# A change to a kernel

A Trainium2 kernel in Tile for eight cores. Each change is traced through the code before it is run; then its result is given, and at the end why.

## The inputs

From the reference program:

~~~python
D_MODEL = 1024
BATCH = 1
SEQ = 2048
DEPTH = 1
EPS = 1e-6
NEG_INF = -1e30
ATTN_HEADS = 8
ATTN_KV_HEADS = 2
ATTN_HEAD_DIM = 64
ATTN_WIDTH = ATTN_HEADS * ATTN_HEAD_DIM
ATTN_KV_WIDTH = ATTN_KV_HEADS * ATTN_HEAD_DIM
WINDOW = 128
BLOCK = 128
NUM_BUCKETS = 32
MAX_DISTANCE = 128
GLA_HEADS = 4
GLA_KEY_DIM = 64
GLA_VALUE_DIM = 128
GLA_KEY_WIDTH = GLA_HEADS * GLA_KEY_DIM
GLA_WIDTH = GLA_HEADS * GLA_VALUE_DIM
GLA_GATE_RANK = 16
GLA_GATE_NORMALIZER = 16.0
GLA_CHUNK = 64
MIX_WIDTH = ATTN_WIDTH + GLA_WIDTH
SPLIT_SIZES = (ATTN_WIDTH, ATTN_KV_WIDTH, ATTN_KV_WIDTH, ATTN_WIDTH,
               GLA_KEY_WIDTH, GLA_KEY_WIDTH, GLA_WIDTH, GLA_WIDTH, GLA_GATE_RANK)
N_IN = sum(SPLIT_SIZES)
kernel_name = "hybrid_swa_sink_gla_parallel_heads"
_drawn_inputs = setup_float32
def setup_float32(seed: int = 0) -> dict:
    key = jax.random.key(0)
    ks = jax.random.split(key, 11)
    nrm = jax.random.normal
    return {
        "x": nrm(ks[0], (BATCH, SEQ, D_MODEL), jnp.float32),
        "norm_gain": 1.0 + 0.01 * nrm(ks[1], (DEPTH, D_MODEL), jnp.float32),
        "w_in": nrm(ks[2], (DEPTH, D_MODEL, N_IN), jnp.float32) * D_MODEL ** -0.5,
        "w_gate_up": nrm(ks[3], (DEPTH, GLA_GATE_RANK, GLA_KEY_WIDTH), jnp.float32) * GLA_GATE_RANK ** -0.5,
        "b_gate": 0.1 * nrm(ks[4], (DEPTH, GLA_KEY_WIDTH), jnp.float32),
        "rel_bias": 0.1 * nrm(ks[5], (NUM_BUCKETS, ATTN_HEADS), jnp.float32),
        "sinks": 0.5 * nrm(ks[6], (DEPTH, ATTN_HEADS), jnp.float32),
        "gla_norm_gain": 1.0 + 0.01 * nrm(ks[7], (DEPTH, GLA_VALUE_DIM), jnp.float32),
        "w_out": nrm(ks[8], (DEPTH, MIX_WIDTH, D_MODEL), jnp.float32) * MIX_WIDTH ** -0.5,
        "final_norm_gain": 1.0 + 0.01 * nrm(ks[9], (D_MODEL,), jnp.float32),
    }
def setup_float32(seed=0):
    import zlib
    import numpy as np
    out = dict(_drawn_inputs(seed))
    spreads = {}
    factors = {'norm_gain': 6.528,
     'b_gate': 3.321,
     'rel_bias': 8.0,
     'sinks': 8.0,
     'gla_norm_gain': 8.0,
     'final_norm_gain': 5.703}
    for name, (base, spread) in spreads.items():
        noise = np.random.default_rng([zlib.crc32(name.encode()), seed]).standard_normal(out[name].shape)
        drawn = base * np.exp(spread * noise) if base else spread * noise
        out[name] = __import__('jax').numpy.asarray(drawn.astype(out[name].dtype))
    for name, factor in factors.items():
        out[name] = (out[name] * factor).astype(out[name].dtype)
    return out
def setup_inputs():
    return {k: jnp.asarray(v).astype(jnp.bfloat16) for k, v in setup_float32(0).items()}
~~~

## The kernel

This version passes the check below.

~~~python
import contextlib
import math
import ml_dtypes
import numpy as np
import concourse.bass as bass
import concourse.tile as tile
from concourse import mybir
from concourse.kernels.custom_comms.operand import DstId, remote_transfer
from concourse.libnrt import PhysicalAddress, logical_to_physical_core_id
from concourse.kernels.custom_comms.operand import get_peer_info
BF = mybir.dt.bfloat16
F32 = mybir.dt.float32
AF = mybir.ActivationFunctionType
OP = mybir.AluOpType
AX = mybir.AxisListType
EPS = 1e-6
NEG = -1e30
POOL = mybir.EngineType.Pool
SP = mybir.EngineType.SP
NR = 8
def input_shard_spec():
    return {"x": (None, ("core_a", "core_b", "hbm"), None)}
def _buckets():
    d = np.arange(128)
    nf = np.maximum(d, 1).astype(np.float32)
    large = 16 + (np.log(nf / np.float32(16)) / np.float32(math.log(8.0)) * np.float32(16)).astype(np.int32)
    return np.where(d < 16, d, np.minimum(large, 31))
def _onehot():
    t = np.zeros((33, 384), np.float32)
    t[32, :] = NEG
    b = _buckets()
    for u in range(127, 255):
        t[b[u - 127], u] = 1.0
        t[32, u] = 0.0
    return t.astype(ml_dtypes.bfloat16)
def _pidtab():
    t = np.zeros((NR, 80), np.float32)
    for r in range(NR):
        m = np.zeros((NR, NR), np.float32)
        for a in range(NR):
            for b in range(NR):
                if a < b < r:
                    m[a, b] = 1.0
        t[r, :64] = m.reshape(-1)
        t[r, 64:72] = np.where(np.arange(NR) < r, 0.0, NEG)
        t[r, 72] = NEG if r == 0 else 0.0
    return t
def _chip(arm):
    rank = arm.logical % NR
    base = arm.logical - rank
    return rank, [
        PhysicalAddress.from_phys(logical_to_physical_core_id(base + r, arm.node_id_4, trn_type="TRN2"), arm.pa.node_id)
        for r in range(NR)
    ]
def _reach(a, b):
    m = get_peer_info(a, b).peer_dma_mask
    return [e for e in range(16) if m >> e & 1]
def _bits(es):
    return sum(1 << e for e in es)
def _spread(me, targets, each):
    got, taken = {}, set()
    for t in sorted(targets, key=lambda t: (len(_reach(me, t)), t.pnc)):
        free = [e for e in _reach(me, t) if e not in taken][:each]
        assert len(free) == each, (me, t, free)
        taken.update(free)
        got[t.pnc] = _bits(free)
    return got
def kernel(tc, ins, outs):
    nc = tc.nc
    x = ins["x"]
    w_in = ins["w_in"][0]
    w_out = ins["w_out"][0]
    out = outs[0]
    V_, A_, T_, G_, S_ = nc.vector, nc.scalar, nc.tensor, nc.gpsimd, nc.sync
    ENG = mybir.EngineType
    hot_d = nc.inline_tensor(_onehot(), name="onehot_c")
    pid_d = nc.inline_tensor(_pidtab(), name="pid_c")
    vb_d = nc.dram_tensor("vbias", [8, 384], BF, kind="Internal")
    with (
        tc.sbuf_pool(name="sb", bufs=1) as sb,
        tc.sbuf_pool(name="wk", bufs=2) as wk,
        tc.psum_pool(name="ps", bufs=8) as ps,
        contextlib.ExitStack() as order,
    ):
        order.enter_context(tc.manual_schedule(engines={ENG.PE, ENG.Activation, ENG.DVE, ENG.Pool, ENG.SP}))
        def bank(name):
            return ps.tile([128, 512], F32, name=name, tag="bank")
        def bankb(name):
            return ps.tile([128, 1024], BF, name=name, tag="bank")
        def t_(shape, dt, name):
            return sb.tile(shape, dt, name=name)
        xs = t_([128, 2, 1024], BF, "xs")
        xr = x[0].rearrange("(t p) d -> p t d", p=128)
        for t in range(2):
            S_.dma_start(out=xs[:, t], in_=xr[:, t])
        wv = w_in.rearrange("(k p) c -> p k c", p=128)
        def wload(tile_, a, b, eng=S_):
            eng.dma_start(out=tile_, in_=wv[:, :, a:b])
        ALL = t_([128, 2, 8, 1024], BF, "ALL")
        OUT = [ALL[:, t, 0] for t in range(2)]
        wz = t_([128, 512], BF, "wz")
        V_.memset(wz[:], 0.0)
        one1 = t_([128, 1], F32, "one1")
        V_.memset(one1[:], 1.0)
        G = t_([128, 8, 260], BF, "G")
        relb = t_([64, 8], BF, "relb")
        V_.memset(relb[:], 1.0)
        rT = t_([32, 256], BF, "rT")
        V_.memset(rT[:], 1.0)
        V_.memset(G[:], 0.0)
        gain8 = t_([8, 128], BF, "gain8")
        A_.dma_start(out=gain8[:], in_=ins["norm_gain"][0].rearrange("(k p) -> k p", p=128))
        junk1 = t_([128, 1], F32, "junk1")
        A_.activation(junk1[:], one1[:], AF.Softplus)
        ident = t_([128, 128], BF, "ident")
        G_.memset(ident[:], 1.0)
        G_.affine_select(out=ident[:], in_=ident[:], pattern=[[1, 128]], compare_op=OP.is_equal, fill=0.0, base=0, channel_multiplier=-1)
        flip = t_([128, 128], BF, "flip")
        G_.memset(flip[:], 1.0)
        G_.affine_select(out=flip[:], in_=flip[:], pattern=[[1, 128]], compare_op=OP.is_equal, fill=0.0, base=-127, channel_multiplier=1)
        pid = G_.partition_id()
        pidt = t_([128, 80], F32, "pidt")
        nhalf = t_([128, 4], F32, "nhalf")
        G_.memset(nhalf[:], -0.5)
        onesf = t_([128, 128], F32, "onesf")
        G_.memset(onesf[:], 1.0)
        reset = t_([128, 4, 128], F32, "reset")
        G_.memset(reset[:], 1.0)
        G_.memset(reset[:, :, 0:1], 0.0)
        Wkvr = t_([128, 8, 272], BF, "Wkvr")
        wload(Wkvr[:, :, 256:272], 2816, 2832)
        for hk in range(2):
            S_.dma_start(out=Wkvr[:, hk * 4 : hk * 4 + 4, 0:256], in_=wv[:, hk * 4 : hk * 4 + 4, 512:768])
        wgu = t_([32, 256], BF, "wgu")
        S_.dma_start(out=wgu[0:16], in_=ins["w_gate_up"][0])
        S_.dma_start(out=wgu[16:17], in_=ins["b_gate"][0:1, :])
        Wkg = t_([128, 8, 256], BF, "Wkg")
        wload(Wkg[:], 1536, 1792)
        Wvg = t_([128, 8, 512], BF, "Wvg")
        wload(Wvg[:], 1792, 2304)
        hT = t_([128, 8, 256], BF, "hT")
        ss = t_([128, 2], F32, "ss")
        wz_ps = bank("wz_ps")
        for _ in range(5):
            T_.matmul(wz_ps[:], lhsT=wz[:, 0:128], rhs=wz[:], start=True, stop=True)
        gainT = t_([128, 8], F32, "gainT")
        V_.tensor_tensor_reduce(OUT[0], xs[:, 0], xs[:, 0], 1.0, 0.0, OP.mult, OP.add, ss[:, 0:1])
        sm_ps = bankb("sm_ps")
        T_.transpose(sm_ps[:, 0:8], gain8[:], ident[0:8, 0:8])
        V_.tensor_copy(gainT[:], sm_ps[:, 0:8])
        A_.dma_start(out=relb[0:32], in_=ins["rel_bias"][:, :])
        hot = t_([33, 384], BF, "hot")
        A_.dma_start(out=hot[:], in_=hot_d[:])
        A_.activation(OUT[1], xs[:, 1], AF.Square, accum_out=ss[:, 1:2])
        for t in range(2):
            tps = [bankb("tp")] * 2 if t == 0 else [bankb("tp"), bankb("tp")]
            for k in range(8):
                T_.transpose(tps[k // 4][:, k * 128 : k * 128 + 128], xs[:, t, k * 128 : k * 128 + 128], ident[:])
            for hk in range(2 - t):
                ks = slice(hk * 4, hk * 4 + 4)
                V_.tensor_tensor(hT[:, ks, t * 128 : t * 128 + 128], tps[hk][:].rearrange("p (k c) -> p k c", k=8)[:, ks], gainT[:, ks].unsqueeze(2).to_broadcast([128, 4, 128]), OP.mult)
        for k in range(4, 8):
            A_.activation(hT[:, k, 128:256], tps[1][:, k * 128 : k * 128 + 128], AF.Copy, scale=gainT[:, k : k + 1])
        sinkb = t_([128, 8], BF, "sinkb")
        A_.dma_start(out=sinkb[:], in_=ins["sinks"][0:1, :].to_broadcast([128, 8]))
        ggain = t_([128, 1], BF, "ggain")
        A_.dma_start(out=ggain[:], in_=ins["gla_norm_gain"][0].rearrange("(p o) -> p o", o=1))
        rr = t_([128, 2], F32, "rr")
        G_.tensor_scalar(rr[:], ss[:], 1.0 / 1024, EPS, OP.mult, OP.add)
        c1 = t_([128, 2], F32, "c1")
        c2 = t_([128, 2], F32, "c2")
        G_.tensor_scalar(c1[:], rr[:], 4.0 / 128, None, OP.mult)
        G_.tensor_scalar(c2[:], rr[:], 4.0 * EPS, None, OP.mult)
        G_.tensor_tensor(rr[:], rr[:], nhalf[:, 0:2], OP.pow)
        G_.dma_start(out=pidt[:], in_=pid_d[bass.ds(pid, 1), :].to_broadcast([128, 80]))
        dg = t_([128, 2, 128], F32, "dg")
        for t in range(2):
            V_.tensor_scalar(dg[:, t], ident[:], rr[:, t : t + 1], None, OP.mult)
        rrh = t_([128, 2], F32, "rrh")
        V_.tensor_scalar(rrh[:], rr[:], 0.5, None, OP.mult)
        Wqa = t_([128, 8, 512], BF, "Wqa")
        wload(Wqa[:], 0, 512)
        def projT(o, wcols):
            for k in range(8):
                T_.matmul(o, lhsT=wcols(k), rhs=hT[:, k], start=k == 0, stop=k == 7)
        def projN(o, t, wcols):
            for k in range(8):
                T_.matmul(o, lhsT=hT[:, k, t * 128 : t * 128 + 128], rhs=wcols(k), start=k == 0, stop=k == 7)
        KT = t_([128, 3, 2, 128], BF, "KT")
        V = t_([128, 3, 128], BF, "V")
        mine = t_([128, 260], BF, "mine")
        with tc.collective(
            replica_groups=[list(range(NR))],
            shared_outs=[G[:], KT[:, 2], V[:, 2], ALL[:, :, 1:8]],
            sems=7,
        ) as cc:
            s_halo, s_state, s_done, *s_q = cc.sems
            vr_ps = bank("vr_ps")
            vr = vr_ps[:, 0:288].rearrange("p (t c) -> p t c", t=2)
            for t in range(2):
                projN(vr[:, t], t, lambda k: Wkvr[:, k, 128:272])
            ka_ps = bank("ka_ps")
            projT(ka_ps[:, 0:256], lambda k: Wkvr[:, k, 0:128])
            rN = t_([128, 2, 16], BF, "rN")
            for t in range(2):
                V_.tensor_scalar(rN[:, t], vr[:, t, 128:144], rr[:, t : t + 1], None, OP.mult)
            rB_ps = bank("rB_ps")
            T_.matmul(rB_ps[:, 0:256], lhsT=onesf[:], rhs=dg[:].rearrange("p a b -> p (a b)"), start=True, stop=True)
            rB = t_([128, 256], F32, "rB")
            A_.copy(rB[:], rB_ps[:, 0:256])
            rB8 = t_([128, 256], F32, "rB8")
            A_.mul(rB8[:], rB_ps[:, 0:256], 0.125)
            rB2 = rB[:].unsqueeze(1).to_broadcast([128, 2, 256])
            V0 = t_([128, 2, 128], BF, "V0")
            for t in range(2):
                A_.activation(V0[:, t], vr[:, t, 0:128], AF.Copy, scale=rr[:, t : t + 1])
            rT_ps = bankb("rT_ps")
            for t in range(2):
                T_.transpose(rT_ps[0:16, t * 128 : t * 128 + 128], rN[:, t], ident[:])
            V_.tensor_copy(rT[0:16], rT_ps[0:16, 0:256])
            vb_ps = bank("vb_ps")
            T_.matmul(vb_ps[0:8, 0:384], lhsT=relb[0:33, :], rhs=hot[:], start=True, stop=True)
            g_ps = bank("g_ps")
            for p in range(2):
                T_.matmul(g_ps[:, p * 256 : p * 256 + 256], lhsT=wgu[0:17, p * 128 : p * 128 + 128], rhs=rT[0:17], start=True, stop=True)
            vb = t_([8, 384], BF, "vb")
            V_.tensor_copy(vb[:], vb_ps[0:8, 0:384])
            S_.dma_start(out=vb_d[:, :], in_=vb[:])
            Wqg = t_([128, 8, 256], BF, "Wqg")
            wload(Wqg[:], 1280, 1536)
            bias1 = t_([128, 8, 256], BF, "bias1")
            S_.dma_start(out=bias1[:], in_=bass.AP(vb_d[:, :].tensor, 0, [[1, 128], [384, 8], [1, 256]]))
            kg_ps = bank("kg_ps")
            projT(kg_ps[:, 0:256], lambda k: Wkg[:, k, 0:128])
            projT(kg_ps[:, 256:512], lambda k: Wkg[:, k, 128:256])
            ga = t_([128, 512], F32, "ga")
            A_.activation(ga[:], g_ps[:], AF.Softplus, scale=-1.0)
            A_.activation(junk1[:], one1[:], AF.Exp)
            B = t_([128, 4, 128], F32, "B")
            V_.tensor_tensor_scan(B[:].rearrange("p a b -> p (a b)"), reset[:].rearrange("p a b -> p (a b)"), ga[:], 0.0, OP.mult, OP.subtract)
            E1 = t_([128, 4, 128], F32, "E1")
            V_.tensor_tensor(E1[:], B[:], B[:, :, 63:64].to_broadcast([128, 4, 128]), OP.subtract)
            sc = t_([128, 3, 4], F32, "sc")
            V_.tensor_copy(sc[:, 0], B[:, :, 127])
            V_.tensor_copy(sc[:, 1], E1[:, :, 127])
            V_.tensor_copy(sc[:, 2], B[:, :, 63])
            fkm = t_([128, 512], BF, "fkm")
            A_.activation(fkm[:], E1[:].rearrange("p a b -> p (a b)"), AF.Exp, scale=-1.0 / 16)
            dc = t_([128, 3, 4], F32, "dc")
            A_.activation(dc[:], sc[:], AF.Exp, scale=1.0 / 16)
            fqm = t_([128, 2, 256], F32, "fqm")
            A_.activation(fqm[:].rearrange("p a b -> p (a b)"), E1[:].rearrange("p a b -> p (a b)"), AF.Exp, scale=1.0 / 16)
            kgT = t_([128, 512], BF, "kgT")
            V_.tensor_tensor(kgT[:].rearrange("p (a b) -> p a b", a=2), kg_ps[:].rearrange("p (a b) -> p a b", a=2), rB2, OP.mult)
            kmT = t_([128, 512], BF, "kmT")
            V_.tensor_tensor(kmT[:], kgT[:], fkm[:], OP.mult)
            for g in range(2):
                kin = slice(g * 64, g * 64 + 64)
                for h in range(2):
                    V_.scalar_tensor_tensor(KT[h * 64 : h * 64 + 64, 0:2, g], ka_ps[kin, 255::-1].rearrange("p (b c) -> p b c", b=2), 0.125, rB[kin, 255::-1].rearrange("p (b c) -> p b c", b=2), OP.mult, OP.mult)
            Vf_ps = bank("Vf_ps")
            T_.matmul(Vf_ps[:, 0:256], lhsT=flip[:], rhs=V0[:].rearrange("p a b -> p (a b)"), start=True, stop=True)
            for t in range(2):
                A_.copy(V[:, 1 - t], Vf_ps[:, t * 128 : t * 128 + 128])
            Bv = B[:].rearrange("p (a t) b -> p a t b", a=2)
            Lt = t_([128, 2], F32, "Lt")
            V_.tensor_tensor(Lt[:], Bv[:, :, 0, 127], Bv[:, :, 1, 127], OP.add)
            V_.tensor_copy(mine[:, 256:258], Lt[:])
            V_.tensor_tensor(mine[:, 258:260], Lt[:], mine[:, 256:258], OP.subtract)
            for arm in tc.SwitchCoreId([POOL], n=256):
                rank, pas = _chip(arm)
                to = pas[(rank + 1) % NR]
                e = _reach(arm.pa, to)[-8:]
                cc.remote_dma_fused([
                    remote_transfer(dst_ids=[DstId(rid=to.rid, pnc=to.pnc)], dma_engine_mask=_bits(e[:4]), remote_sem=s_halo.sem, src=KT[:, 0], dst=KT[:, 2]),
                    remote_transfer(dst_ids=[DstId(rid=to.rid, pnc=to.pnc)], dma_engine_mask=_bits(e[4:]), remote_sem=s_halo.sem, src=V[:, 0], dst=V[:, 2]),
                ])
            cc.wait_inc(s_halo, 8, acquire=[KT[:, 2], V[:, 2]])
            bias0 = t_([128, 8, 256], BF, "bias0")
            biases = [bias0, bias1]
            qT = t_([128, 4, 256], BF, "qT")
            sink = t_([128, 2, 2, 2], F32, "sink")
            V_.tensor_copy(sink[:], sinkb[:].rearrange("p (g i s) -> p g s i", g=2, i=2))
            AT_ps = {}
            ess = [t_([128, 2, 2, 2], F32, f"es{t}") for t in range(2)]
            dens = [t_([128, 2, 2, 2], F32, f"den{t}") for t in range(2)]
            Ps, sc_ps = {}, {}
            def scores(t, g):
                banks = [bank("s_ps") for _ in range(2)]
                for i in range(2):
                    for s in range(2):
                        gs = slice(s * 64, s * 64 + 64)
                        T_.matmul(banks[s][:, i * 256 : i * 256 + 256], lhsT=qT[gs, g * 2 + i, t * 128 : t * 128 + 128], rhs=KT[gs, 1 - t : 3 - t, g], start=True, stop=True)
                sc_ps[t, g] = banks
            SB, MX, NM = {}, {}, {}
            def biased(t, g, parts):
                if (t, g) not in MX:
                    MX[t, g] = t_([128, 2, 2], F32, f"mx{t}{g}")
                    SB[t, g] = wk.tile([128, 2, 2, 256], F32, name="sB")
                for s in parts:
                    for i in range(2):
                        V_.tensor_tensor_reduce(SB[t, g][:, s, i], sc_ps[t, g][s][:, i * 256 : i * 256 + 256], biases[t][:, g * 4 + i * 2 + s], 1.0, sink[:, g, s, i : i + 1], OP.add, OP.max, MX[t, g][:, s, i : i + 1])
            def negmax(t, g):
                nm = NM[t, g] = t_([128, 2, 2], F32, f"nm{t}{g}")
                V_.tensor_scalar(nm[:], MX[t, g][:], -1.0, None, OP.mult)
                V_.tensor_tensor(ess[t][:, g], nm[:], sink[:, g], OP.add)
                return nm[:, 0]
            def exps(t, g, parts):
                if (t, g) not in Ps:
                    Ps[t, g] = wk.tile([128, 2, 2, 256], BF, name="P")
                for s in parts:
                    for i in range(2):
                        A_.activation(Ps[t, g][:, s, i], SB[t, g][:, s, i], AF.Exp, bias=NM[t, g][:, s, i : i + 1], accum_out=dens[t][:, g, s, i : i + 1])
                if 1 in parts:
                    es = ess[t][:, g]
                    A_.activation(es, es, AF.Exp)
            def normaliser(t):
                den = dens[t]
                V_.tensor_tensor(den[:], den[:], ess[t][:], OP.add)
                V_.reciprocal(den[:], den[:])
                V_.tensor_scalar(den[:], den[:], rrh[:, t : t + 1], None, OP.mult)
            PTs, PTps = {}, {}
            def ptrans(t, g):
                P = Ps[t, g]
                PT_ps = bankb("PT_ps")
                for s in range(2):
                    for i in range(2):
                        for kb in range(2):
                            o = kb * 512 + (i * 2 + s) * 128
                            T_.transpose(PT_ps[:, o : o + 128], P[:, s, i, kb * 128 : kb * 128 + 128], ident[:])
                PTps[t, g] = PT_ps
            def ptevac(t, g):
                PT_ps = PTps[t, g]
                PT = wk.tile([128, 2, 4, 128], BF, name="PT")
                PTf = PT[:].rearrange("p a b c -> p (a b c)")
                if (t, g) in ((1, 0), (0, 1)):
                    A_.copy(PTf, PT_ps[:])
                else:
                    V_.tensor_copy(PTf, PT_ps[:])
                PTs[t, g] = PT
            def pv(t):
                AT_ps[t] = bank("AT_ps")
                for g in range(2):
                    for h in range(4):
                        for kb in range(2):
                            T_.matmul(AT_ps[t][:, (g * 4 + h) * 64 : (g * 4 + h) * 64 + 64], lhsT=PTs[t, g][:, kb, h], rhs=V[:, 1 - t + kb, g * 64 : g * 64 + 64], start=kb == 0, stop=kb == 1)
            def zproj(t, W):
                z_ps = bank("z_ps")
                projN(z_ps[:], t, lambda k: W[:, k])
                return z_ps
            def ztanh(t, z_ps):
                th = wk.tile([128, 512], F32, name="th")
                A_.activation(th[:], z_ps[:], AF.Tanh, scale=rrh[:, t : t + 1])
                return z_ps, th
            def zsilu(t, z, name):
                z_ps, th = z
                zs = t_([128, 512], BF, f"{name}{t}")
                V_.scalar_tensor_tensor(zs[:], th[:], 1.0, z_ps[:], OP.add, OP.mult)
                return zs
            def zscale(t, zs):
                zc = t_([128, 512], F32, f"zc{t}")
                for g in range(2):
                    c = slice(g * 256, g * 256 + 256)
                    (G_ if g == 0 else V_).tensor_tensor(zc[:, c].rearrange("p (i s d) -> p i s d", i=2, s=2), zs[:, c].rearrange("p (i s d) -> p i s d", i=2, s=2), dens[t][:, g].rearrange("p s i -> p i s").unsqueeze(3).to_broadcast([128, 2, 2, 64]), OP.mult)
                return zc
            def mixattn(t, zc):
                mixN = wk.tile([128, 512], BF, name="mixN")
                V_.tensor_tensor(mixN[:], AT_ps[t][:], zc[:], OP.mult)
                return mixN
            def transp4(src):
                m_ps = bankb("m_ps")
                for j in range(4):
                    T_.transpose(m_ps[:, j * 128 : j * 128 + 128], src[:, j * 128 : j * 128 + 128], ident[:])
                return m_ps
            def mevac(m_ps, scale, name):
                m = t_([128, 4, 128], BF, name)
                if scale is None:
                    A_.copy(m[:].rearrange("p a b -> p (a b)"), m_ps[:, 0:512])
                else:
                    A_.activation(m[:].rearrange("p a b -> p (a b)"), m_ps[:, 0:512], AF.Copy, scale=scale)
                return m
            qps = [bank("q_ps0"), bank("q_ps1")]
            def qproj(j):
                projT(qps[j // 2][:, j % 2 * 256 : j % 2 * 256 + 256], lambda k: Wqa[:, k, j * 128 : j * 128 + 128])
            def qevac(jj):
                V_.tensor_tensor(qT[:, jj * 2 : jj * 2 + 2], qps[jj][:].rearrange("p (a b) -> p a b", a=2), rB2, OP.mult)
            def dcb(kind, t):
                return dc[:, kind].rearrange("p (a t) -> p a t", t=2)[:, :, t].unsqueeze(2).to_broadcast([128, 2, 128])
            def pv2(ap):
                return ap.rearrange("p (a b) -> p a b", a=2)
            ATm = [t_([128, 512], BF, f"ATm{t}") for t in range(2)]
            vg = [t_([128, 512], BF, f"vg{t}") for t in range(2)]
            def vgproj(t):
                vg_ps = bank("vg_ps")
                projN(vg_ps[:], t, lambda k: Wvg[:, k])
                A_.activation(vg[t][:], vg_ps[:], AF.Copy, scale=rr[:, t : t + 1])
            def chunk(t):
                U_ps = bank("U_ps")
                for h in range(4):
                    p, s = h // 2, h % 2
                    T_.matmul(U_ps[s * 64 : s * 64 + 64, p * 128 : p * 128 + 128], lhsT=ke[:, p * 2 + t, s * 64 : s * 64 + 64], rhs=vg[t][:, h * 128 : h * 128 + 128], start=True, stop=True)
                return U_ps
            vgproj(0)
            ke_ps = bankb("ke_ps")
            for a in range(4):
                T_.transpose(ke_ps[:, a * 128 : a * 128 + 128], kmT[:, a * 128 : a * 128 + 128], ident[:])
            ke = t_([128, 4, 128], BF, "ke")
            V_.tensor_copy(ke[:].rearrange("p a b -> p (a b)"), ke_ps[:, 0:512])
            Wza = t_([128, 8, 512], BF, "Wza")
            V_.tensor_copy(Wza[:, 0, 0:2], ke[:, 0, 0:2])
            S_.dma_start(out=Wza[:, 0:4], in_=wv[:, 0:4, 768:1280])
            vgproj(1)
            U_ps = chunk(0)
            U0 = t_([128, 256], F32, "U0")
            V_.tensor_tensor(pv2(U0[:]), pv2(U_ps[:, 0:256]), dcb(1, 0), OP.mult)
            U2 = t_([128, 256], F32, "U2")
            V_.tensor_tensor(pv2(U2[:]), pv2(U0[:]), dcb(0, 1), OP.mult)
            qproj(0)
            U_ps = chunk(1)
            for p in range(2):
                c = slice(p * 128, p * 128 + 128)
                V_.scalar_tensor_tensor(mine[:, c], U_ps[:, c], dc[:, 1, p * 2 + 1 : p * 2 + 2], U2[:, c], OP.mult, OP.add)
            V_.tensor_copy(Wza[:, 4, 0:2], mine[:, 0:2])
            S_.dma_start(out=Wza[:, 4:8], in_=wv[:, 4:8, 768:1280])
            Wzg = t_([128, 8, 512], BF, "Wzg")
            V_.tensor_copy(Wzg[:, 0, 0:2], mine[:, 0:2])
            wload(Wzg[:], 2304, 2816)
            qproj(1)
            qproj(2)
            qproj(3)
            qevac(0)
            qevac(1)
            G_.tensor_tensor(fqm[:], fqm[:], rB8[:].unsqueeze(1).to_broadcast([128, 2, 256]), OP.mult)
            for arm in tc.SwitchCoreId([POOL], n=256):
                rank, pas = _chip(arm)
                others = [pas[r] for r in range(NR) if r != rank]
                masks = _spread(arm.pa, others, 2)
                cc.remote_dma_fused([
                    remote_transfer(dst_ids=[DstId(rid=o.rid, pnc=o.pnc)], dma_engine_mask=masks[o.pnc], remote_sem=s_state.sem, src=mine[:], dst=G[:, rank])
                    for o in others
                ])
            cc.wait_inc(s_state, 14, acquire=[G[:]], expected_ns=4500)
            G_.tensor_copy(bias0[:, :, 0:128], bias1[:, :, 0:128])
            G_.tensor_tensor(bias0[:, :, 128:256], bias1[:, :, 128:256], pidt[:, 72:73].unsqueeze(2).to_broadcast([128, 8, 128]), OP.add)
            gg = t_([128, 1], F32, "gg")
            V_.tensor_copy(gg[:], ggain[:])
            Sb = []
            lw = t_([128, 2, 8, 8], F32, "lw")
            Lr = t_([128, 2, 8], F32, "Lr")
            lws = t_([128, 2, 8], F32, "lws")
            wts = t_([128, 2, 8], F32, "wts")
            def incoming_weights():
                G_.tensor_tensor(Lr[:].rearrange("p a r -> p r a"), G[:, :, 256:258], G[:, :, 258:260], OP.add)
                for p in range(2):
                    G_.tensor_tensor(lw[:, p], pidt[:, 0:64].rearrange("p (a b) -> p a b", a=8), Lr[:, p].unsqueeze(1).to_broadcast([128, 8, 8]), OP.mult)
                V_.tensor_reduce(lws[:].rearrange("p a b -> p (a b)"), lw[:].rearrange("p a b c -> p (a b) c"), axis=AX.X, op=OP.add)
                G_.tensor_tensor(lws[:], lws[:], pidt[:, 64:72].unsqueeze(1).to_broadcast([128, 2, 8]), OP.add)
            def incoming_exp():
                A_.activation(wts[:], lws[:], AF.Exp, scale=1.0 / 16)
            wd = t_([128, 2, 7, 128], BF, "wd")
            def incoming_diag():
                for p in range(2):
                    G_.tensor_tensor(wd[:, p], ident[:].unsqueeze(1).to_broadcast([128, 7, 128]), wts[:, p, 0:7].unsqueeze(2).to_broadcast([128, 7, 128]), OP.mult)
            S1 = t_([128, 256], F32, "S1")
            def incoming_sum():
                S0_ps = bank("S0_ps")
                for p in range(2):
                    c = slice(p * 128, p * 128 + 128)
                    for r in range(7):
                        T_.matmul(S0_ps[:, c], lhsT=wd[:, p, r], rhs=G[:, r, c], start=r == 0, stop=r == 6)
                return S0_ps
            def incoming_state(S0_ps):
                V_.tensor_tensor(pv2(S1[:]), pv2(S0_ps[:, 0:256]), dcb(0, 0), OP.mult)
                V_.tensor_tensor(S1[:], S1[:], U0[:], OP.add)
                Sb.extend([t_([128, 256], BF, f"Sb{t}") for t in range(2)])
                V_.tensor_tensor(pv2(Sb[1][:]), pv2(S1[:]), dcb(2, 1), OP.mult)
                V_.tensor_tensor(pv2(Sb[0][:]), pv2(S0_ps[:, 0:256]), dcb(2, 0), OP.mult)
            def gla_o(t):
                o_ps = [bank("o_ps0"), bank("o_ps1")]
                for h in range(4):
                    p, s = h // 2, h % 2
                    hv = slice(h * 128, h * 128 + 128)
                    T_.matmul(o_ps[s][:, p * 128 : p * 128 + 128], lhsT=ATm[t][:, hv], rhs=vg[t][:, hv], start=p == 0, stop=False)
                for h in range(4):
                    p, s = h // 2, h % 2
                    gs = slice(s * 64, s * 64 + 64)
                    c = slice((p * 2 + t) * 128, (p * 2 + t) * 128 + 128)
                    pc = slice(p * 128, p * 128 + 128)
                    T_.matmul(o_ps[s][:, pc], lhsT=qmT[gs, c], rhs=Sb[t][gs, pc], start=False, stop=p == 1)
                return o_ps
            def gla_squares(t, o_ps):
                oss = t_([128, 4], F32, f"oss{t}")
                for h in range(4):
                    osq = wk.tile([128, 128], BF, name="osq")
                    A_.activation(osq[:], o_ps[h % 2][:, (h // 2) * 128 : (h // 2) * 128 + 128], AF.Square, accum_out=oss[:, h : h + 1])
                return oss
            def gla_rms(t, oss):
                V_.tensor_scalar(oss[:], oss[:], c1[:, t : t + 1], c2[:, t : t + 1], OP.mult, OP.add)
                G_.tensor_tensor(oss[:], oss[:], nhalf[:], OP.pow)
            def gla_og(t, o_ps):
                og = wk.tile([128, 512], F32, name="og")
                zv = zgs[t][:].rearrange("p (a s b) -> p s a b", a=2, s=2)
                for s in range(2):
                    V_.tensor_tensor(og[:].rearrange("p (a s b) -> p s a b", a=2, s=2)[:, s], pv2(o_ps[s][:, 0:256]), zv[:, s], OP.mult)
                return og
            def gla_gate(og, oss):
                gl = wk.tile([128, 512], BF, name="gl")
                for h in range(4):
                    hv = slice(h * 128, h * 128 + 128)
                    V_.tensor_scalar(gl[:, hv], og[:, hv], oss[:, h : h + 1], None, OP.mult)
                return gl
            yh_ps = {}
            pairm = t_([128, 2, 64], F32, "pairm")
            G_.memset(pairm[:], 1.0 / 1024)
            G_.affine_select(out=pairm[:, 0], in_=pairm[:, 0], pattern=[[1, 64]], compare_op=OP.is_equal, fill=0.0, base=0, channel_multiplier=-1)
            G_.affine_select(out=pairm[:, 1], in_=pairm[:, 1], pattern=[[1, 64]], compare_op=OP.is_equal, fill=0.0, base=64, channel_multiplier=-1)
            G_.tensor_tensor(pairm[:, 0], pairm[:, 0], pairm[:, 1], OP.add)
            G_.tensor_copy(pairm[:, 1], pairm[:, 0])
            def half_part(t, hh, m, k0, first, last, ks=range(4)):
                if first:
                    yh_ps[t, hh] = bank(f"yh_ps{hh}")
                hs = slice(hh * 64, hh * 64 + 64)
                def both(lhsT, rhs, start, stop):
                    for n in range(2):
                        T_.matmul(yh_ps[t, hh][n * 64 : n * 64 + 64, :], lhsT=lhsT, rhs=rhs[:, n * 512 : n * 512 + 512], start=start, stop=stop)
                if first and (t, hh) != (1, 1):
                    both(ident[:, hs], xs[:, t], True, False)
                    first = False
                for k in ks:
                    both(m[:, k, hs], Wo[:, k0 + k], first and k == 0, last and k == 3)
            def half_residual(t, hh):
                ysum = sb.tile([128, 512], F32, name="ysum")
                V_.tensor_tensor(ysum[:], yh_ps[t, hh][:], xh[:], OP.add)
                yh_ps[t, hh] = ysum
            def half_squares(t, hh):
                yss = t_([128, 1], F32, f"yhss{t}{hh}")
                ysq = wk.tile([128, 512], BF, name="ysq")
                A_.activation(ysq[:], yh_ps[t, hh][:], AF.Square, accum_out=yss[:])
                return yss
            def half_gain(t, hh):
                yg = wk.tile([128, 512], F32, name="yg")
                V_.tensor_tensor(yg[:], yh_ps[t, hh][:], fgain2[:], OP.mult)
                return yg
            def half_sum(yss):
                r_ps = bank("r_ps")
                T_.matmul(r_ps[:, 0:1], lhsT=pairm[:].rearrange("p a b -> p (a b)"), rhs=yss[:], start=True, stop=True)
                return r_ps
            epsb = t_([128, 1], F32, "epsb")
            G_.memset(epsb[:], EPS)
            def half_rms(t, hh, r_ps):
                yr = t_([128, 1], F32, f"yr{t}{hh}")
                if t == 1:
                    V_.tensor_scalar(yr[:], r_ps[:, 0:1], EPS, None, OP.add)
                    G_.tensor_tensor(yr[:], yr[:], nhalf[:, 0:1], OP.pow)
                else:
                    A_.activation(yr[:], r_ps[:, 0:1], AF.Sqrt, bias=epsb[:])
                    V_.reciprocal(yr[:], yr[:])
                return yr
            def half_out(t, hh, yg, yr):
                c, wide = hh * 512, 512 if t else 320
                V_.tensor_scalar(OUT[t][:, c : c + wide], yg[:, 0:wide], yr[:], None, OP.mult)
                if wide < 512:
                    A_.activation(OUT[t][:, c + wide : c + 512], yg[:, wide:512], AF.Copy, scale=yr[:])
            ov = out[0].rearrange("(r t h p) (n d) -> t h n p r d", t=2, h=2, p=64, n=2)
            def piece(t, hh):
                return s_q[(1 - t) * 2 + hh], slice(hh * 512, hh * 512 + 512)
            def send(*pieces):
                for arm in tc.SwitchCoreId([POOL], n=256):
                    rank, pas = _chip(arm)
                    if rank == 0:
                        continue
                    me, to = arm.pa, pas[0]
                    for t, hh in pieces:
                        sem, c = piece(t, hh)
                        cc.remote_dma_fused([
                            remote_transfer(dst_ids=[DstId(rid=to.rid, pnc=to.pnc)], dma_engine_mask=_bits(_reach(me, to)[-8:]), remote_sem=sem.sem, src=ALL[:, t, 0, c], dst=ALL[:, t, rank, c])
                        ], local_sem=s_done)
                    if (0, 1) in pieces:
                        cc.wait_inc(s_done, 4 * 8, acquire_for_writing=[OUT[0], OUT[1]], block_collective=True)
            def receive():
                for arm in tc.SwitchCoreId([POOL, SP], n=256):
                    rank, pas = _chip(arm)
                    if rank:
                        continue
                    def store(t, hh, r0, r1):
                        c = piece(t, hh)[1]
                        for n in range(2):
                            S_.dma_start(out=ov[t, hh, n][:, r0:r1], in_=ALL[n * 64 : n * 64 + 64, t, r0:r1, c])
                    def arrived(t, hh):
                        sem, c = piece(t, hh)
                        cc.wait_inc(sem, 7 * 8, acquire=[ALL[:, t, 1:8, c]])
                        store(t, hh, 1, 8)
                    store(1, 0, 0, 1)
                    arrived(1, 0)
                    store(1, 1, 0, 1)
                    arrived(1, 1)
                    store(0, 0, 0, 1)
                    store(0, 1, 0, 1)
                    arrived(0, 0)
                    arrived(0, 1)
            def gla_A(t):
                A_ps = [bank("A_ps0"), bank("A_ps1")]
                for p in range(2):
                    for s in range(2):
                        gs = slice(s * 64, s * 64 + 64)
                        c = slice((p * 2 + t) * 128, (p * 2 + t) * 128 + 128)
                        T_.matmul(A_ps[s][:, p * 128 : p * 128 + 128], lhsT=kmT[gs, c], rhs=qmT[gs, c], start=True, stop=True)
                return A_ps
            def gla_mask(t, A_ps):
                Am = ATm[t][:].rearrange("p (a s b) -> p s a b", a=2, s=2)
                for s in range(2):
                    A_.copy(Am[:, s], pv2(A_ps[s][:, 0:256]))
                Af = ATm[t][:].rearrange("p (h b) -> p h b", h=4)
                G_.affine_select(out=Af, in_=Af, pattern=[[0, 4], [1, 128]], compare_op=OP.is_ge, fill=0.0, base=0, channel_multiplier=-1)
            scores(1, 0)
            biased(1, 0, (0, 1))
            late = negmax(1, 0)
            fgain2 = t_([128, 512], BF, "fgain2")
            V_.tensor_copy(fgain2[:, 0:2], late[:])
            for n in range(2):
                S_.dma_start(out=fgain2[n * 64 : n * 64 + 64], in_=ins["final_norm_gain"][n * 512 : n * 512 + 512].rearrange("(o d) -> o d", o=1).to_broadcast([64, 512]))
            xh = t_([128, 512], BF, "xh")
            V_.tensor_copy(xh[:, 0:2], late[:])
            for n in range(2):
                S_.dma_start(out=xh[n * 64 : n * 64 + 64], in_=x[0, 192:256, n * 512 : n * 512 + 512])
            Wo = t_([128, 8, 1024], BF, "Wo")
            V_.tensor_copy(Wo[:, 0:8:4, 0:2], late[:].unsqueeze(1).to_broadcast([128, 2, 2]))
            for hf in range(2):
                S_.dma_start(out=Wo[:, hf * 4 : hf * 4 + 4], in_=w_out[hf * 512 : hf * 512 + 512].rearrange("(h p) c -> p h c", p=128))
            exps(1, 0, (0, 1))
            qg_ps = bank("qg_ps")
            for p in range(2):
                projT(qg_ps[:, p * 256 : p * 256 + 256], lambda k: Wqg[:, k, p * 128 : p * 128 + 128])
            qmT = t_([128, 512], BF, "qmT")
            zgs = {}
            scores(1, 1)
            scores(0, 0)
            biased(1, 1, (0, 1))
            incoming_weights()
            negmax(1, 1)
            incoming_exp()
            exps(1, 1, (0, 1))
            V_.tensor_tensor(qmT[:], qg_ps[:], fqm[:].rearrange("p a b -> p (a b)"), OP.mult)
            incoming_diag()
            z1 = zproj(1, Wza)
            th1 = ztanh(1, z1)
            biased(0, 0, (0, 1))
            negmax(0, 0)
            ptrans(1, 0)
            ptevac(1, 0)
            z0 = zproj(0, Wza)
            za1 = zsilu(1, th1, "za")
            th0 = ztanh(0, z0)
            ptrans(1, 1)
            ptevac(1, 1)
            A1 = gla_A(1)
            A0 = gla_A(0)
            normaliser(1)
            zc1 = zscale(1, za1)
            gla_mask(1, A1)
            gla_mask(0, A0)
            S0_ps = incoming_sum()
            za0 = zsilu(0, th0, "za")
            exps(0, 0, (0, 1))
            incoming_state(S0_ps)
            z1 = zproj(1, Wzg)
            th1 = ztanh(1, z1)
            o1 = gla_o(1)
            pv(1)
            mixN1 = mixattn(1, zc1)
            zgs[1] = zsilu(1, th1, "zg")
            oss1 = gla_squares(1, o1)
            gla_rms(1, oss1)
            og1 = gla_og(1, o1)
            scores(0, 1)
            z0 = zproj(0, Wzg)
            th0 = ztanh(0, z0)
            gl1 = gla_gate(og1, oss1)
            biased(0, 1, (0, 1))
            negmax(0, 1)
            ma1 = transp4(mixN1)
            mixa1 = mevac(ma1, None, "mixa1")
            o0 = gla_o(0)
            mg1 = transp4(gl1)
            mixg1 = mevac(mg1, gg[:], "mixg1")
            zgs[0] = zsilu(0, th0, "zg")
            oss0 = gla_squares(0, o0)
            gla_rms(0, oss0)
            og0 = gla_og(0, o0)
            half_part(1, 0, mixa1, 0, True, False)
            half_part(1, 0, mixg1, 4, False, True)
            exps(0, 1, (0,))
            yss10 = half_squares(1, 0)
            exps(0, 1, (1,))
            ptrans(0, 0)
            half_part(1, 1, mixa1, 0, True, False, (0, 1))
            yg10 = half_gain(1, 0)
            r10 = half_sum(yss10)
            yr10 = half_rms(1, 0, r10)
            gl0 = gla_gate(og0, oss0)
            half_out(1, 0, yg10, yr10)
            send((1, 0))
            ptevac(0, 0)
            half_part(1, 1, mixa1, 0, False, False, (2, 3))
            normaliser(0)
            zc0 = zscale(0, za0)
            ptrans(0, 1)
            ptevac(0, 1)
            mg0 = transp4(gl0)
            mixg0 = mevac(mg0, gg[:], "mixg0")
            half_part(1, 1, mixg1, 4, False, True)
            half_residual(1, 1)
            yss11 = half_squares(1, 1)
            pv(0)
            mixN0 = mixattn(0, zc0)
            yg11 = half_gain(1, 1)
            half_part(0, 0, mixg0, 4, True, False, (0,))
            r11 = half_sum(yss11)
            yr11 = half_rms(1, 1, r11)
            half_out(1, 1, yg11, yr11)
            send((1, 1))
            A_.activation(junk1[:], one1[:], AF.Sqrt)
            half_part(0, 0, mixg0, 4, False, False, (1, 2, 3))
            ma0 = transp4(mixN0)
            mixa0 = mevac(ma0, None, "mixa0")
            half_part(0, 1, mixg0, 4, True, False, (0, 1))
            half_part(0, 0, mixa0, 0, False, True)
            yss00 = half_squares(0, 0)
            yg00 = half_gain(0, 0)
            half_part(0, 1, mixg0, 4, False, False, (2, 3))
            r00 = half_sum(yss00)
            yr00 = half_rms(0, 0, r00)
            half_out(0, 0, yg00, yr00)
            half_part(0, 1, mixa0, 0, False, True)
            yss01 = half_squares(0, 1)
            yg01 = half_gain(0, 1)
            r01 = half_sum(yss01)
            yr01 = half_rms(0, 1, r01)
            half_out(0, 1, yg01, yr01)
            send((0, 0), (0, 1))
            receive()
~~~

## The check

Each version is built for the chip and then run in the instruction-level simulator with its race detector on. The run must end, and the outputs must be finite and agree with the reference within bounds. A version can fail by a data race, a semaphore race, a deadlock, NaN or inf, wrong values, a read of memory that it has not written, or a refusal by the build. The simulator fills memory that was never written with NaN and refuses most reads of bytes that still belong to an earlier tile. Tile gives a tile its slot at its first write; tiles of one tag take their slots in the order in which the code first writes them, while other ready work may be reordered; a deadlock over slots is found when the kernel is built. The race detector takes semaphore waits and drains, with what follows from them, as order. Queue order serves between TensorE's matmuls and transposes, except in the row-tile case below; on another engine it does not order a compute instruction's write after an earlier compute instruction's read, whatever the distance. It also counts as data races, when nothing orders them, two engines on one PSUM bank and 32-partition quadrant, reads included; two matmuls from different row tiles of one tiling mode into one bank and quadrant; and two Pool instructions in which different Q7 cores both read or both write the same 16 partitions, the cores being counted from each operand's start partition. A wait on an engine's compute instruction covers its earlier compute instructions. Most reads of SBUF or PSUM bytes last written under another tensor's name are refused, padding included.

## Change 1, to the kernel above

~~~diff
--- before.py
+++ after.py
@@ -144,14 +144,14 @@
         for _ in range(5):
             T_.matmul(wz_ps[:], lhsT=wz[:, 0:128], rhs=wz[:], start=True, stop=True)
         gainT = t_([128, 8], F32, "gainT")
-        V_.tensor_tensor_reduce(OUT[0], xs[:, 0], xs[:, 0], 1.0, 0.0, OP.mult, OP.add, ss[:, 0:1])
         sm_ps = bankb("sm_ps")
         T_.transpose(sm_ps[:, 0:8], gain8[:], ident[0:8, 0:8])
         V_.tensor_copy(gainT[:], sm_ps[:, 0:8])
         A_.dma_start(out=relb[0:32], in_=ins["rel_bias"][:, :])
         hot = t_([33, 384], BF, "hot")
         A_.dma_start(out=hot[:], in_=hot_d[:])
-        A_.activation(OUT[1], xs[:, 1], AF.Square, accum_out=ss[:, 1:2])
+        for t in range(2):
+            A_.activation(OUT[t], xs[:, t], AF.Square, accum_out=ss[:, t : t + 1])
         for t in range(2):
             tps = [bankb("tp")] * 2 if t == 0 else [bankb("tp"), bankb("tp")]
             for k in range(8):
@@ -523,14 +523,14 @@
                 def both(lhsT, rhs, start, stop):
                     for n in range(2):
                         T_.matmul(yh_ps[t, hh][n * 64 : n * 64 + 64, :], lhsT=lhsT, rhs=rhs[:, n * 512 : n * 512 + 512], start=start, stop=stop)
-                if first and (t, hh) != (1, 1):
+                if first and t == 0:
                     both(ident[:, hs], xs[:, t], True, False)
                     first = False
                 for k in ks:
                     both(m[:, k, hs], Wo[:, k0 + k], first and k == 0, last and k == 3)
             def half_residual(t, hh):
-                ysum = sb.tile([128, 512], F32, name="ysum")
-                V_.tensor_tensor(ysum[:], yh_ps[t, hh][:], xh[:], OP.add)
+                ysum = t_([128, 512], F32, f"ysum{hh}")
+                V_.tensor_tensor(ysum[:], yh_ps[t, hh][:], xh[:, hh], OP.add)
                 yh_ps[t, hh] = ysum
             def half_squares(t, hh):
                 yss = t_([128, 1], F32, f"yhss{t}{hh}")
@@ -619,10 +619,10 @@
             V_.tensor_copy(fgain2[:, 0:2], late[:])
             for n in range(2):
                 S_.dma_start(out=fgain2[n * 64 : n * 64 + 64], in_=ins["final_norm_gain"][n * 512 : n * 512 + 512].rearrange("(o d) -> o d", o=1).to_broadcast([64, 512]))
-            xh = t_([128, 512], BF, "xh")
-            V_.tensor_copy(xh[:, 0:2], late[:])
+            xh = t_([128, 2, 512], BF, "xh")
+            V_.tensor_copy(xh[:, :, 0:2], late[:].unsqueeze(1).to_broadcast([128, 2, 2]))
             for n in range(2):
-                S_.dma_start(out=xh[n * 64 : n * 64 + 64], in_=x[0, 192:256, n * 512 : n * 512 + 512])
+                S_.dma_start(out=xh[n * 64 : n * 64 + 64], in_=x[0, 128:256, n * 512 : n * 512 + 512].rearrange("(h p) d -> p h d", h=2))
             Wo = t_([128, 8, 1024], BF, "Wo")
             V_.tensor_copy(Wo[:, 0:8:4, 0:2], late[:].unsqueeze(1).to_broadcast([128, 2, 2]))
             for hf in range(2):
@@ -690,6 +690,7 @@
             half_part(1, 0, mixa1, 0, True, False)
             half_part(1, 0, mixg1, 4, False, True)
             exps(0, 1, (0,))
+            half_residual(1, 0)
             yss10 = half_squares(1, 0)
             exps(0, 1, (1,))
             ptrans(0, 0)
@@ -706,23 +707,22 @@
             zc0 = zscale(0, za0)
             ptrans(0, 1)
             ptevac(0, 1)
+            half_part(1, 1, mixg1, 4, False, True)
             mg0 = transp4(gl0)
             mixg0 = mevac(mg0, gg[:], "mixg0")
-            half_part(1, 1, mixg1, 4, False, True)
+            A_.activation(junk1[:], one1[:], AF.Sqrt)
             half_residual(1, 1)
             yss11 = half_squares(1, 1)
             pv(0)
             mixN0 = mixattn(0, zc0)
             yg11 = half_gain(1, 1)
-            half_part(0, 0, mixg0, 4, True, False, (0,))
+            half_part(0, 0, mixg0, 4, True, False)
+            ma0 = transp4(mixN0)
             r11 = half_sum(yss11)
+            mixa0 = mevac(ma0, None, "mixa0")
             yr11 = half_rms(1, 1, r11)
             half_out(1, 1, yg11, yr11)
             send((1, 1))
-            A_.activation(junk1[:], one1[:], AF.Sqrt)
-            half_part(0, 0, mixg0, 4, False, False, (1, 2, 3))
-            ma0 = transp4(mixN0)
-            mixa0 = mevac(ma0, None, "mixa0")
             half_part(0, 1, mixg0, 4, True, False, (0, 1))
             half_part(0, 0, mixa0, 0, False, True)
             yss00 = half_squares(0, 0)
~~~

### Trace

1. Hunks in order.
 - Hunk 1: the Vector `tensor_tensor_reduce` into `OUT[0]`, `ss[:, 0:1]` goes; ScalarE Square now does both `t`.
 - Hunk 2: `half_part` adds the identity residual only for `t == 0`. `half_residual` makes `ysum{hh}`, [128,512] F32, and reads `xh[:, hh]`.
 - Hunk 3: `xh` becomes [128,2,512] BF, with a wider placeholder copy and two wider loads.
 - Hunk 4: `half_residual(1, 0)` is inserted.
 - Hunk 5: the second part of (1,1), the Sqrt table warm-up, `half_part(0, 0, mixg0, ...)`, `transp4(mixN0)` and `mevac(ma0)` move.

2. Squares: does `ss` still get both columns before `G_.tensor_scalar(rr[:], ss[:], ...)`? Trip t=0 writes `OUT[0]` and `ss[:, 0:1]`; t=1 writes `OUT[1]` and `ss[:, 1:2]`. Inputs are SBUF bf16, and the accumulator output is F32. Pool's read of `ss` now depends on ScalarE alone, and Tile makes that wait. The scratch in `OUT[0]` is overwritten later by `half_out(0, ...)`, a tracked write after write. The added ScalarE instruction waits only for `xs[:, 0]`, whose load is first on SP, so nothing circular arises.

3. Accumulation flags: does (1,0) still start its banks? `half_part(1, 0, mixa1, 0, True, False)` skips the identity, so `first` stays True. At k=0 both n matmuls carry start=True, one at partitions 0–63 and one at 64–127. k=1,2,3 accumulate, then mixg1 k=0..3, with stop at k=3. The Trainium skill's PSUM page says that a first matmul clears the bits of its bank over the quadrants it writes; the two n halves are disjoint quadrants, so the second start cannot clear the first's. For (1,1) the flags are as before: start at k=0, `(2, 3)` without, then mixg1. For (0,0) the identity starts, then mixg0 k=0..3, then mixa0 with stop. Every group has one start per region.

4. Is the residual counted once, with the right rows? For t=0 it comes from the identity alone. For t=1, `xh` holds `x[0, 128:256, ...]` viewed `(h p) d -> p h d`. Partition n*64+p, index h, column d is row 128+64h+p, column 512n+d. `yh_ps[1, hh][n*64+p, d]` is output row 64·hh+p of tile 1, column 512n+d. For hh=1, p=0 that is row 192, the old load's first row. For hh=0, p=63 it is row 191. All are right, and the F32 sum loses nothing.

5. Is `xh` loaded before its reads? The placeholder `V_.tensor_copy(xh[:, :, 0:2], late[:]...)` is [128,2,2] on both sides. The two DMAs, [64,2,512] each, cover partitions 0–63 and 64–127, both h and all columns. SBUF partitions come from dim 0, and the last dim is contiguous. `half_residual` waits on both through Tile.

6. `half_residual(1, 0)` stands before `half_squares(1, 0)` and `half_gain(1, 0)`. It replaces `yh_ps[1, 0]` with `ysum0`, which those two then read, as F32 in SBUF. The Vector add has one PSUM input. `half_out(1, 0)` uses `yg10` only. On Vector it waits for the mixg1 matmuls of (1,0), whose inputs come from `gl1`, earlier on Vector, and `mevac` on ScalarE. No later Vector instruction is needed.

7. Do the PSUM slots close on the new order? Number the bank tiles from yh(1,0)=0: PT(0,0)=1, yh(1,1)=2, r10=3, PT(0,1)=4, mg0=5, AT(0)=6, yh(0,0)=7, ma0=8, r11=9, yh(0,1)=10, r00=11. With eight slots, ma0 can follow yh(1,0), released by `half_residual(1, 0)`. r11 follows PT(0,0), evacuated before. yh(0,1) follows yh(1,1), released by `half_residual(1, 1)`. r00 follows r10, read by `half_rms`. Each release stands earlier in program order.

8. Do the moved instructions form a cycle? PE: pv(0), half_part(0,0), transp4(mixN0), half_sum(yss11). Vector: half_residual(1,1), mixN0, yg11, then yr11. ScalarE: mixg0, Sqrt, yss11, mixa0. mixN0 needs pv(0) and zc0, both earlier. ma0 needs mixN0. r11 needs yss11, which precedes mixa0 on ScalarE. yr11 needs r11. Every edge points back. The last Exp, `exps(0, 1, (1,))`, stands before the Sqrt warm-up, and no numeric result depends on that dummy.

9. Semaphores: the `send` and `receive` text is untouched. `half_out(1, 1)` still precedes `send((1, 1))`, and `half_out(1, 0)` still precedes `send((1, 0))`. Counts 7*8 and 4*8 stand.

10. Space: ysum0 beside ysum1 adds 2048 bytes, and xh adds 1024. The limit has to be compared in bytes per partition. Each SBUF tile is padded to 32 bytes. Running sums of `sb` before the change:
 - xs through reset: 46336.
 - Wkvr 4352, wgu 512, Wkg 4096, Wvg 8192, hT 4096: 67584.
 - ss, gainT, hot, sinkb, ggain, rr, c1, c2, dg, rrh: 69632.
 - Wqa 8192, KT 1536, V 768, mine 544: 80672.
 - rN 64, rB and rB8 2048, V0 512, vb 768, Wqg 4096, bias1 4096: 92256.
 - ga, B, E1 6144, sc and dc 128, fkm 1024, fqm 2048, kgT and kmT 2048, Lt 32: 103680.
 - bias0 4096, qT 2048, sink 32, es/den 128, mx/nm 256: 110240.
 - za/zg 4096, zc 4096, mixa/mixg 4096, ATm/vg 4096, ke 1024: 127648.
 - Wza 8192, U0/U2 2048, Wzg 8192, gg 32: 146112.
 - lw, Lr, lws, wts 704, wd 3584, S1 1024, Sb 1024: 152448.
 - oss 64, pairm 512, epsb 32, ysum 2048, yhss/yr 256: 155360.
 - fgain2 1024, xh 1024, Wo 16384, qmT 1024: 174816.

11. `wk` at two slots: sB 8192, P 4096, PT 4096, th 4096, mixN 2048, osq 512, og 4096, gl 2048, ysq 2048, yg 4096, in all 35328. Before: 210144. After: 213216. The Trainium skill's SBUF page gives 224 KiB less 16 KiB of descriptor scratch, about 208 KiB, which is 212992. The old version fits with 2848 bytes left; the new one needs 3072 more and overshoots by 224. Does padding decide it? Without padding the total is about 774 bytes lower, 212442, which would fit. The 32-byte padding is the stated rule, so the overshoot stands, though narrowly. All these names are separate tags of pools open to the end, so none shares space.

12. Weighing: flags, rows, slots, order and semaphores close. The riskiest data access, `half_residual(1, 0)` reading `xh[:, 0]`, closes with the widened load of step 5. What remains is space, 224 bytes over a limit that is itself given as approximate. It would be met at the build, before anything runs. The forecast is a refusal for lack of SBUF, with real doubt because of the small margin.

Verdict before the run: the build refuses it (chance of passing: 42 in 100).

### Result

The version was refused by the build.

~~~text
ValueError: Not enough space for pool "wk" with 34.5 kb per partition, max_allocated=0 in MemoryType.SB. There was 34.125 kb per partition left
Pool allocated at kernel.py:105
~~~

## Trying a fix

Step 11 found this: pool "wk" asks 34.5 kb (its 35328 bytes) and 34.125 kb is left, so 384 bytes lack, not 224. The separate `ysum0` costs 2048; its last readers precede `half_residual(1, 1)`, so one `ysum` slot suffices.

~~~diff
--- before.py
+++ after.py
@@ -530,5 +530,5 @@
                     both(m[:, k, hs], Wo[:, k0 + k], first and k == 0, last and k == 3)
             def half_residual(t, hh):
-                ysum = t_([128, 512], F32, f"ysum{hh}")
+                ysum = sb.tile([128, 512], F32, name="ysum")
                 V_.tensor_tensor(ysum[:], yh_ps[t, hh][:], xh[:, hh], OP.add)
                 yh_ps[t, hh] = ysum
~~~

One shared slot frees 2048 bytes, so 36.125 kb faces the 34.5 kb of "wk" and 1.625 kb stays spare. The second sum must wait for `half_squares(1, 0)` and `half_gain(1, 0)`, both earlier in program order, so no cycle arises. A fault in the moved PE or ScalarE instructions could still show, but their slots and edges point back. Chance of passing: 90 in 100.

The patched version passed the check.

The run confirms that the pools now fit and that the moved instructions pass the check together; no hunk was tested alone, and the patched version was not run on a chip. The patch cures the fault by taking back one name of the change. It gives up only that the two sums may live at once. `xh`, 1024 bytes wider, stays and needs no mending.

## Why change 1 failed

The rule is the builder's, and the message states it: what a pool asks per partition must fit in what SBUF has left. In a pool at `bufs=1` each tag, here each name, keeps its own slot. Before the change `half_residual` was called once and `xh` was half as wide, so 3072 bytes fewer were taken and 2688 were spare.

On a chip. The build refuses this version, so no program exists and nothing reaches a chip.

The trace in hindsight. The forecast was right. Steps 10 and 11 decided it: they charged the second `ysum` and the wider `xh`, and summed `wk` to the size that the message gives.

Two figures in step 11 are false. "overshoots by 224": the shortfall is 384 bytes. "fits with 2848 bytes left": it follows that 2688 were left. Step 12 repeats the first in "224 bytes over". The other 160 bytes lie in the limit or in allocations not printed, since the limit was taken from an approximate figure. Step 6's "uses `yg10` only" is also not exact: `half_out(1, 0, yg10, yr10)` reads `yr10` as well, though neither is the PSUM tile, so nothing turns on it.

The refusal settles that the pools do not fit; the message does not show how much of the sum is padding. The patched version keeps the remaining edits, and the run named no second fault.

To carry over. When a change gives a helper's tile one name per call in a `bufs=1` pool, or widens a tile there, add its bytes to a nearly full SBUF total, and ask whether the earlier tile is already read before the next write, so that one name would serve.
